# A change to a kernel

A Trainium2 kernel in raw Bass. Each change is traced through the code before it is run; then its result is given, and at the end why.

## The inputs

From the reference program:

~~~python
D_MODEL = 2048
BATCH = 1
SEQ = 256
DEPTH = 2
N_HEADS = 16
HEAD_DIM = D_MODEL // N_HEADS
BRANCH = N_HEADS * HEAD_DIM
PLE_DIM = 256
ROPE_THETA = 10000.0
SB_Q_BLOCK = 128
MOBA_BLOCK = 256
MOBA_TOPK = 3
MOBA_Q_CHUNK = 64
N_A = DEPTH // 2
N_B = DEPTH - N_A
DEEPNORM_ALPHA = (2.0 * DEPTH) ** 0.25
DEEPNORM_BETA = (8.0 * DEPTH) ** -0.25
LN_EPS = 1e-5
NEG_BIG = -1e30
kernel_name = 'yoco_stickbreak_moba_hybrid'
_drawn_inputs = setup_inputs
def setup_inputs(seed: int = 0) -> dict:
    key = jax.random.key(seed)
    ks = jax.random.split(key, 13)
    f32 = jnp.float32
    def nrm(k, shape, scale):
        return jax.random.normal(k, shape, f32) * scale
    return {
        'x': nrm(ks[0], (BATCH, SEQ, D_MODEL), 1.0),
        'p': nrm(ks[1], (DEPTH, BATCH, SEQ, PLE_DIM), 1.0),
        'w_in_a': nrm(ks[2], (N_A, D_MODEL, 4 * BRANCH), D_MODEL ** -0.5),
        'w_out_a': nrm(ks[3], (N_A, BRANCH, D_MODEL), BRANCH ** -0.5 * DEEPNORM_BETA),
        'w_kv': nrm(ks[4], (D_MODEL, 2 * BRANCH), D_MODEL ** -0.5),
        'ln_kv_g': 1.0 + nrm(ks[5], (D_MODEL,), 0.02),
        'ln_kv_b': nrm(ks[6], (D_MODEL,), 0.02),
        'w_in_b': nrm(ks[7], (N_B, D_MODEL, 2 * BRANCH), D_MODEL ** -0.5),
        'w_out_b': nrm(ks[8], (N_B, BRANCH, D_MODEL), BRANCH ** -0.5 * DEEPNORM_BETA),
        'ln_g': 1.0 + nrm(ks[9], (DEPTH, D_MODEL), 0.02),
        'ln_b': nrm(ks[10], (DEPTH, D_MODEL), 0.02),
        'w_ple': nrm(ks[11], (DEPTH, PLE_DIM, D_MODEL), PLE_DIM ** -0.5),
        'w_ple_gate': nrm(ks[12], (DEPTH, D_MODEL, D_MODEL), D_MODEL ** -0.5),
    }
def setup_inputs(seed=0):
    import zlib
    import numpy as np
    out = dict(_drawn_inputs(seed))
    spreads = {}
    factors = {'ln_kv_g': 8.0, 'ln_kv_b': 8.0}
    for name, (base, spread) in spreads.items():
        noise = np.random.default_rng([zlib.crc32(name.encode()), seed]).standard_normal(out[name].shape)
        drawn = base * np.exp(spread * noise) if base else spread * noise
        out[name] = jnp.asarray(drawn.astype(out[name].dtype))
    for name, factor in factors.items():
        out[name] = (out[name] * factor).astype(out[name].dtype)
    return out
~~~

## The kernel

This version passes the check below. Parts that the changes do not touch are left out, as marked.

~~~python
import math
from contextlib import ExitStack
import concourse.bass as bass
import numpy as np
from concourse import mybir
F32 = mybir.dt.float32
F32R = mybir.dt.float32r
BF16 = mybir.dt.bfloat16
ALU = mybir.AluOpType
ACT = mybir.ActivationFunctionType
AX = mybir.AxisListType
P = 128
NEG = -1e30
LN_EPS = 1e-5
COLS = 512
PIECE_K = 2
# ... lines 17 to 19 left out
SQUARE = 32
MOVED = 16 * (P // SQUARE) ** 2
def build(nc, xt, x, pt, w_in_a, w_out_a, w_kv, w_in_b, w_out_b, w_ple, w_ple_gate,
          ln_rows, ln_cols, rope, out):
    D, T = xt.shape
    TT = T // P
    KT = D // P
    DH = P
    HG = COLS // DH
    G = D // COLS
# ... lines 30 to 34 left out
    SC = 3 * P
# ... lines 36 to 65 left out
    with ExitStack() as ctx:
        def sb(name, shape, dt=F32):
            return ctx.enter_context(nc.sbuf_tensor(name, [P, *shape], dt))
        def sem(name):
            return ctx.enter_context(nc.semaphore(name))
# ... lines 71 to 73 left out
        act0 = sb("act0", [2, KT, T], F32R)
        act1 = sb("act1", [2, KT, T], F32R)
# ... lines 76 to 78 left out
        q_parts = nc.alloc_sbuf_tensor_at("q_parts", [P, 2, HG, T], F32R, offset=big1_at)
        k_parts = nc.alloc_sbuf_tensor_at("k_parts", [P, 2, HG, P], F32R, offset=big1_at + 4 * 2 * HG * T)
        sp_parts = nc.alloc_sbuf_tensor_at("sp_parts", [P, 2, 2, 2, SC], F32R, offset=big1_at)
        w_parts = nc.alloc_sbuf_tensor_at("w_parts", [P, 2, 2, 2, T], F32R, offset=big1_at)
        heads = sb("heads", [3 * HG * T + 2 * 2 * SC])
        v_or_z_at = nc.sbuf_base
        v_or_z = sb("v_or_z", [TT, COLS])
        v_parts = nc.alloc_sbuf_tensor_at("v_parts", [P, 2, COLS], F32R, offset=v_or_z_at)
        stage_at = nc.sbuf_base
        stage = sb("stage", [HG * T])
        q1_parts = nc.alloc_sbuf_tensor_at("q1_parts", [P, 2, HG, P], F32R, offset=stage_at)
        v1_parts = nc.alloc_sbuf_tensor_at("v1_parts", [P, 2, COLS], F32R, offset=stage_at)
        ident = sb("ident", [P])
        neg_upper = sb("neg_upper", [P], F32R)
        neg_ones = sb("neg_ones", [P], F32R)
        past = sb("past", [P])
        not_past = sb("not_past", [P], BF16)
        future = sb("future", [P], BF16)
        cos_sin = sb("cos_sin", [2, TT, HALF])
        ln_col = sb("ln_col", [3, 2, KT])
        stats = sb("stats", [TT, G, 6])
        moments = sb("moments", [TT, 2])
        var_eps = sb("var_eps", [TT])
        minus_half = sb("minus_half", [TT])
        rstd = sb("rstd", [TT])
        shift = sb("shift", [TT])
        neg_max = sb("neg_max", [2, 2 * TT])
        row_sum = sb("row_sum", [2, 2 * TT])
        acc = ctx.enter_context(nc.psum_tensor("acc", [P, 4 * COLS], F32))
        aux = ctx.enter_context(nc.psum_tensor("aux", [P, 4 * COLS], F32))
        x2_spill = nc.dram_tensor("x2_spill", [T, D], F32).ap()
        tokens = "p (t n) -> p t n"
        qn, kn, vn_a, zn = (big0[:, i * TT * COLS:(i + 1) * TT * COLS] for i in range(4))
        vn_a = vn_a.rearrange(tokens, t=TT)
        q_scaled = qn.rearrange("p (h t) -> p h t", t=T)
        k_own = kn[:, 0:HG * P].rearrange("p (h t) -> p h t", t=P)
        q_all = big0[:, :].rearrange("p (h t) -> p h t", t=T)
        sz_all = big1[:, :].rearrange("p (h t) -> p h t", t=T)
        x_raw = big1[:, :].rearrange("p (k t) -> p k t", t=T)
        res = [big1[:, :].rearrange(tokens, t=TT), big0[:, :].rearrange(tokens, t=TT)]
        ple = [big0[:, :].rearrange(tokens, t=TT), big1[:, :].rearrange(tokens, t=TT)]
        HT = HG * T
        kT = heads[:, 0:HT].rearrange("p (h t) -> p h t", t=T)
# ... lines 122 to 130 stand in the diff
        def squares(ap):
            return ap.rearrange("p (a x c) -> p x a c", a=NS, c=SQUARE)
        def by_square(ap):
            return ap.rearrange("p h (t a c) -> p (h t) a c", a=NS, c=SQUARE)
        def turned_rows(ap):
# ... lines 136 to 143 stand in the diff
            return w1_parts[:, s, b].rearrange("p h (q a c) -> p (h q) a c", a=NS, c=SQUARE)
        vz_flat = v_or_z.rearrange("p t n -> p (t n)")
        kT_flat, qT_flat, gt_flat = heads[:, 0:HT], heads[:, HT:2 * HT], heads[:, 2 * HT + 4 * SC:]
        kT_x, qT_x, gt_x, stage_x = (squares(ap) for ap in (kT_flat, qT_flat, gt_flat, stage[:, :]))
        sz_a = zn.rearrange("p (h t) -> p h t", t=T)
        rope_tmp = heads[:, 0:HT].rearrange("p (t h d) -> p t h d", t=TT, d=DH)
        roped_out = heads[:, 2 * HT:3 * HT].rearrange("p (t h d) -> p t h d", t=TT, d=DH)
        roped_rows = heads[:, 2 * HT:3 * HT].rearrange(tokens, t=TT)
        stage_kt = stage[:, :].rearrange("p (k t) -> p k t", t=T)
        stage_tn = stage[:, :].rearrange(tokens, t=TT)
        p_raw = stage[:, 0:PIECE_K * T].rearrange("p (k t) -> p k t", t=T)
        neg_upper_raw, neg_ones_raw = stage[:, 0:P], stage[:, P:2 * P]
        k1_parts = act1[:, :, KT - HG:KT, :]
        w1_parts = k1_parts.rearrange("p s (b h) t -> p s b h t", b=2)
        p_act = act0[:, :, KT - PIECE_K:KT, :]
        p_last = act1[:, :, 0:PIECE_K, :]
        LAST_PARTS = ((0, 0, COLS), (1, 0, COLS // 2), (1, COLS // 2, COLS))
        aux_b = aux[:, :].rearrange("p (b n) -> p b n", n=COLS)
        aux_kt = [aux[:, 0:HT].rearrange("p (k t) -> p k t", t=T),
                  aux[:, HT:2 * HT].rearrange("p (k t) -> p k t", t=T)]
        def acc_of(parity):
            if isinstance(parity, int):
                return acc[:, parity * 2 * COLS:(parity + 1) * 2 * COLS].rearrange(tokens, t=TT)
            return acc[:, bass.ts(parity, 2 * COLS)].rearrange(tokens, t=TT)
        def quarter(ap, c):
            return ap[:, HG * c:HG * c + HG] if isinstance(c, int) else ap[:, bass.ds(c * HG, HG)]
        def columns(ap, c):
            return ap[:, :, COLS * c:COLS * c + COLS] if isinstance(c, int) else ap[:, :, bass.ts(c, COLS)]
        def scores_of(b):
            return aux_b[:, 2 * b:2 * b + 2, 0:SC]
        w_landed = [sem(f"dma_w_landed{i}") for i in range(RAWS)]
        x_landed = [sem(f"dma_x_landed{i}") for i in range(PC)]
        x_half_landed = [sem(f"dma_x_half_landed{i}") for i in range(RAWS)]
        w_half_landed = [sem(f"dma_w_half_landed{i}") for i in range(RAWS)]
        x_half_hi = sem("act_x_half_hi")
        w_half_hi = sem("act_w_half_hi")
        x_half_lo = sem("dve_x_half_lo")
# ... lines 181 to 202 left out
        w_ready = sem("act_w_ready")
        sp_hi = sem("act_sp_hi")
        q_hi = sem("act_q_hi")
        k_hi = sem("act_k_hi")
        v_hi = sem("act_v_hi")
        weights_hi = sem("act_weights_hi")
        sz_ready = sem("act_sz_ready")
        ple_evac = sem("act_ple_evac")
        sig_ready = sem("act_sig_ready")
        normed_1 = sem("act_normed_1")
        lo_ready = sem("dve_lo_ready")
        act_ready = sem("dve_operand_ready")
        p_ready = sem("dve_p_ready")
        chunk_evac = sem("dve_chunk_evac")
        tile_0_added = sem("dve_tile_0_added")
        masked = sem("dve_masked")
        sp_raw = sem("dve_sp_raw")
        sp_ready = sem("dve_sp_ready")
        sp_lo = sem("dve_sp_lo")
        q_lo = sem("dve_q_lo")
        k_lo = sem("dve_k_lo")
        v_lo = sem("dve_v_lo")
        weights_lo = sem("dve_weights_lo")
        gated = sem("dve_gated")
        rope_mul = sem("dve_rope_mul")
        roped = sem("dve_roped")
        neg_max_ready = sem("dve_neg_max_ready")
        inv_ready = sem("dve_inv_ready")
        probs_ready = sem("dve_probs_ready")
        stats_done = sem("dve_stats_done")
        moments_done = sem("dve_moments_done")
        var_done = sem("dve_var_done")
        shift_done = sem("dve_shift_done")
        normed_0 = sem("dve_normed_0")
        full_ready = sem("dve_full_ready")
        x2_ready = sem("dve_x2_ready")
        q_moved = sem("dma_q_moved")
# ... lines 240 to 246 stand in the diff
        x2_turned = sem("dve_x2_turned")
        ln_turned = sem("dve_ln_turned")
        piece_used = sem("pe_piece_used")
        tile_0_done = sem("pe_tile_0_done")
        last_ple = sem("pe_last_ple")
        p_kept = sem("act_p_kept")
        last_product = sem("dve_last_product")
        kT_psum = sem("pe_kT_psum")
        scores_ready = sem("pe_scores_ready")
        cum_ready = sem("pe_cum_ready")
        pv_done = sem("pe_pv_done")
        lnT_psum = sem("pe_lnT_psum")
        x2T_psum = sem("pe_x2T_psum")
        block = ctx.enter_context(nc.Block())
        @block.sync
        def _(sp):
            def load(n, r, matrix, j, c):
                rows = matrix[j * PIECE_K * P:(j + 1) * PIECE_K * P, :]
                cols = rows[:, c * COLS:(c + 1) * COLS] if isinstance(c, int) else rows[:, bass.ts(c, COLS)]
                if not isinstance(n, int) or n >= RAWS:
                    sp.wait_ge(lo_ready, n - RAWS + 1)
                sp.dma_start(raw[:, r % RAWS], cols.rearrange("(k p) n -> p k n", p=P)) \
                    .then_inc(w_landed[r % RAWS], 16)
            def load_chunk(n, base, matrix, c):
                for j in range(PC):
                    load(n + j, (base + j) % SPLITS, matrix, j, c)
            wa = w_in_a[0]
            for j in range(RAWS):
                for i, (x_sem, w_sem) in enumerate(((x_half_landed[j], w_half_landed[j]), (x_landed[j], w_landed[j]))):
                    rows = slice((j * PIECE_K + i) * P, (j * PIECE_K + i + 1) * P)
                    sp.dma_start(x_raw[:, PIECE_K * j + i], xt[rows, :]).then_inc(x_sem, 16)
                    if j > 0:
                        sp.dma_start(raw[:, j, i], wa[rows, 0:COLS]).then_inc(w_sem, 16)
            for j in range(RAWS, PC):
                sp.dma_start(x_raw[:, PIECE_K * j:PIECE_K * (j + 1), :],
                             xt[j * PIECE_K * P:(j + 1) * PIECE_K * P, :].rearrange("(k p) t -> p k t", p=P)) \
                    .then_inc(x_landed[j], 16)
# ... lines 284 to 320 left out
        def _(pool):
# ... lines 322 to 347 left out
                    .then_inc(rstd_done, 1)
            pool.wait_ge(act_ready, PC)
            pool.wait_ge(masks_done, 1)
            pool.wait_ge(piece_used, 1)
            load_p(0)
            pool.dma_start(cos_sin[:, :, :, :], rope).then_inc(tables_landed, 16)
            pool.dma_start(ln_col[:, :, :, :], ln_cols).then_inc(tables_landed, 16)
            def exchange(turned, count, dst, src, moved, width=HT // NS):
                pool.wait_ge(turned, count)
                for a in range(NS):
                    for g in range(NS):
                        pool.dma_start(dst[g * SQUARE:(g + 1) * SQUARE, a * width:(a + 1) * width],
                                       src[a * SQUARE:(a + 1) * SQUARE, g * width:(g + 1) * width]) \
                            .then_inc(moved, 16)
            for g in range(G):
                exchange(chunk_evac, g * 4 + 1, qT_flat, qn, q_moved)
                exchange(chunk_evac, g * 4 + 2, kT_flat, kn, k_moved)
                exchange(chunk_evac, g * 4 + 4, gt_flat, zn, z_moved)
            pool.wait_ge(pv_done, 2 * G)
            load_res(0, x)
            pool.wait_ge(act_ready, S_OUT[0] + G)
            load_ln_rows(0)
            inverse_std(0)
            for c in range(G):
                if 0 < c < G - 1:
                    pool.wait_ge(act_ready, S_X2 + c)
                if c < G - 1:
                    exchange(x2_turned, c + 1, stage[:, :], vz_flat, x2_moved)
                pool.wait_ge(x2_ready, c + 1)
                pool.dma_start(x2_spill[:, c * COLS:(c + 1) * COLS].rearrange("(t p) n -> p t n", p=P),
                               columns(res[0], c)).then_inc(x2_spilled, 16)
            inverse_std(1)
            for c in range(G):
                exchange(ln_turned, c + 1, gt_flat, stage[:, :], ln_moved)
                exchange(q_turned, c + 1, qT_flat, kT_flat, q_moved)
            for c in range(G):
                pool.wait_ge(sz_ready, c + G)
                exchange(chunk_evac, c + (C_Z + 1), gt_flat, vz_flat, z_moved)
# ... lines 386 to 399 stand in the diff
            load_ln_rows(1)
            inverse_std(2)
        @block.scalar
        def _(act):
            def split(n, r):
                act.wait_ge(w_landed[r % RAWS], n * 4 + (16 - 4 * (r % RAWS)))
                if not isinstance(n, int) or n >= SPLITS:
                    act.wait_ge(piece_used, n - SPLITS + 1)
                nc.scalar.activation(w_hi[:, r], raw[:, r % RAWS], ACT.Copy).then_inc(hi_ready, 1)
            def pieces(n, base, after=None, count=PC, before=None):
                for j in range(count):
                    for step in (before or {}).get(j, ()):
                        step()
                    if not isinstance(n, int) or n + j + SPLITS < PIECES:
                        split(n + (j + SPLITS), (base + j) % SPLITS)
                    for step in (after or {}).get(j, ()):
                        step()
            def operand_hi(dst, src, c):
                nc.scalar.activation(quarter(dst[:, 0], c), src, ACT.Copy).then_inc(act_hi, 1)
            def copy_qT(k, dst):
                act.wait_ge(q_moved, k * MOVED + MOVED)
                nc.scalar.activation(by_square(dst), qT_x, ACT.Copy, scale=SCALE).then_inc(qT_ready, 1)
            def q_copies(k):
                act.wait_ge(q_moved, k * MOVED + MOVED)
                nc.scalar.activation(by_square(q_scaled), qT_x, ACT.Copy, scale=SCALE).then_inc(qT_ready, 1)
                nc.scalar.activation(by_square(q_parts[:, 0]), qT_x, ACT.Copy, scale=SCALE).then_inc(q_hi, 1)
            def k_copies(k):
                act.wait_ge(k_moved, k * MOVED + MOVED)
                nc.scalar.activation(by_square(k_own), kT_x[:, 1::TT], ACT.Copy).then_inc(kT_ready, 1)
                nc.scalar.activation(by_square(k_parts[:, 0]), kT_x[:, 0::TT], ACT.Copy).then_inc(k_hi, 1)
            def values_hi(k):
                act.wait_ge(piece_used, k * (4 * PC) + 3 * PC)
                nc.scalar.activation(v_parts[:, 0], acc_of(0)[:, 0], ACT.Copy).then_inc(v_hi, 1)
            def stick_weights_hi(k, b):
                act.wait_ge(w_ready, k * 2 + (b + 1))
                act.wait_ge(cum_ready, k * 2 + 2)
                nc.scalar.activation(w_parts[:, 0, b], prob[:, b, :, 0:T], ACT.Copy).then_inc(weights_hi, 1)
            def k_copies_b(k):
                act.wait_ge(kT_psum, k - (G - 1))
                nc.scalar.activation(kT[:, :, 0:P], aux_kt[1][:, :, 0:P], ACT.Copy).then_inc(kT_ready, 1)
                nc.scalar.activation(k1_parts[:, 0], aux_kt[1], ACT.Copy).then_inc(k_hi, 1)
            def queries_hi_b(k):
                nc.scalar.activation(q1_parts[:, 0], quarter(q_all, k - G)[:, :, P:T], ACT.Copy).then_inc(q_hi, 1)
            def values_hi_b(k, n_end):
                act.wait_ge(piece_used, n_end)
                act.wait_ge(scores_ready, k * 2 + 2)
                nc.scalar.activation(v1_parts[:, 0], acc_of(1)[:, 0], ACT.Copy).then_inc(v_hi, 1)
            def exp_abs(k, b):
                act.wait_ge(scores_ready, k * 2 + (b + 1))
                nc.scalar.activation(prob[:, b], scores_of(b), ACT.Abs).then_inc(abs_done, 1)
                act.wait_ge(abs_done, k * 2 + (b + 1))
                nc.scalar.activation(prob[:, b], prob[:, b], ACT.Exp, scale=-1.0).then_inc(exp_done, 1)
            def log_1p(k):
                for b in range(2):
                    act.wait_ge(exp_done, k * 2 + (b + 1))
                    nc.scalar.activation(prob[:, b], prob[:, b], ACT.Ln, bias=1.0).then_inc(ln_done, 1)
            def softplus_hi(k, b):
                act.wait_ge(sp_ready, k * 2 + (b + 1))
                nc.scalar.activation(sp_parts[:, 0, b], prob[:, b], ACT.Copy).then_inc(sp_hi, 1)
            def stick_weights(k, b):
                act.wait_ge(masked, k * 2 + (b + 1))
                nc.scalar.activation(prob[:, b], scores_of(b), ACT.Exp).then_inc(w_ready, 1)
            def silu_z(k, dst):
                act.wait_ge(z_moved, k * MOVED + MOVED)
                nc.scalar.activation(by_square(dst), gt_x, ACT.Silu).then_inc(sz_ready, 1)
            def gated_hi(k, c):
                act.wait_ge(gated, k + 1)
                operand_hi(act1, gt, c)
            def silu_z_group(k):
                act.wait_ge(act_ready, k + S_OUT[0])
                silu_z(k, sz_a)
            def softmax_exp(k, b):
                act.wait_ge(neg_max_ready, (k - G) * 2 + (b + 1))
                for t in range(TT):
                    for h in range(2):
                        lo, hi = (0, P) if t == 0 else (P, SC)
                        i = 2 * t + h
                        last = nc.scalar.activation(prob[:, b, h, lo:hi], aux_b[:, 2 * b + h, lo:hi], ACT.Exp,
                                                    bias=neg_max[:, b, i:i + 1],
# ... lines 479 to 486 stand in the diff
            for j in range(RAWS):
                for i, (x_sem, w_sem, x_done, w_done) in enumerate((
                        (x_half_landed[j], w_half_landed[j], x_half_hi, w_half_hi),
                        (x_landed[j], w_landed[j], act_hi, hi_ready))):
                    act.wait_ge(x_sem, 16)
                    nc.scalar.activation(act0[:, 0, PIECE_K * j + i], x_raw[:, PIECE_K * j + i], ACT.Copy) \
                        .then_inc(x_done, 1)
                    act.wait_ge(w_sem, 16)
                    nc.scalar.activation(w_hi[:, j, i], raw[:, j, i], ACT.Copy).then_inc(w_done, 1)
            for j in range(RAWS, PC):
                act.wait_ge(x_landed[j], 16)
                part = slice(PIECE_K * j, PIECE_K * (j + 1))
                nc.scalar.activation(act0[:, 0, part], x_raw[:, part], ACT.Copy).then_inc(act_hi, 1)
                split(j, j)
            act.wait_ge(consts_done, 12)
            nc.scalar.activation(neg_upper[:, :], neg_upper_raw, ACT.Copy)
            nc.scalar.activation(neg_ones[:, :], neg_ones_raw, ACT.Copy).then_inc(masks_done, 1)
            def after_k(k):
                return {5: [lambda: q_copies(k)]}
            def after_v(k):
                return {4: [lambda: k_copies(k)], 6: [lambda: exp_abs(k, 0)],
                        7: [lambda: values_hi(k), lambda: exp_abs(k, 1), lambda: log_1p(k)]}
            def after_z(k):
                return {0: [lambda: softplus_hi(k, 0)], 1: [lambda: softplus_hi(k, 1)],
                        5: [lambda: stick_weights(k, 0)],
                        6: [lambda: stick_weights(k, 1), lambda: stick_weights_hi(k, 0)],
                        7: [lambda: stick_weights_hi(k, 1)]}
            def gate_group(k):
                return {5: [lambda: silu_z_group(k)], 6: [lambda: gated_hi(k, k)]}
            pieces(0, 0)
            pieces(PC, 0, {3: [lambda: q_copies(0)]})
            with act.Fori(0, G - 1) as g:
                n = g * (4 * PC) + 2 * PC
                pieces(n, 0, after_v(g))
                pieces(n + PC, 0, after_z(g))
                pieces(n + 2 * PC, 0, gate_group(g))
                pieces(n + 3 * PC, 0, after_k(g + 1))
            pieces(N_OUT[0] - 2 * PC, 0, after_v(G - 1))
            pieces(N_OUT[0] - PC, 0, after_z(G - 1))
            def split_p(layer):
                act.wait_ge(p_landed, 16 * (layer + 1))
                act.wait_ge(piece_used, N_OUT[layer])
                nc.scalar.activation(p_act[:, 0], p_raw, ACT.Copy).then_inc(p_hi, 1)
            def ple_out(layer, c):
                act.wait_ge(piece_used, N_PLE[layer] + c + 1)
                src = (aux if c < 2 else acc)[:, (c % 2) * 2 * COLS:(c % 2 + 1) * 2 * COLS]
                nc.scalar.activation(columns(ple[layer], c), src.rearrange(tokens, t=TT), ACT.Copy) \
# ... lines 534 to 541 left out
            def sigmoid_gate(layer, c, parity):
# ... lines 543 to 545 left out
                if layer == 0 and not isinstance(c, int):
                    act.wait_ge(x2_moved, c * MOVED)
                nc.scalar.activation(stage_tn if layer else v_or_z[:, :, :], acc_of(parity), ACT.Sigmoid) \
                    .then_inc(sig_ready, 1)
            def x2_hi(c):
                act.wait_ge(x2_moved, c * MOVED + MOVED)
                nc.scalar.activation(by_square(quarter(act1[:, 0], c)), stage_x, ACT.Copy).then_inc(act_hi, 1)
# ... lines 553 to 555 left out
            def keep_p():
                act.wait_ge(p_ready, LAYERS)
                act.wait_ge(piece_used, N_PLE[1])
                nc.scalar.activation(p_last, p_act.bitcast(F32), ACT.Copy).then_inc(p_kept, 1)
# ... lines 560 to 586 left out
            def normalise_x2(c):
                normalise(1, columns(res[0], c), v_or_z)
# ... lines 589 to 613 left out
        def _(dve):
# ... lines 615 to 633 left out
            def softplus(k, b):
# ... lines 635 to 638 left out
                for h in range(2):
                    diagonal = prob[:, b, h].rearrange("p (s c) -> p s c", c=P)[:, 0:3:2]
                    last = nc.vector.tensor_tensor(diagonal, diagonal,
                                                   past[:, :].unsqueeze(1).broadcast_to((P, 2, P)), ALU.mult)
                last.then_inc(sp_ready, 1)
# ... lines 644 to 663 left out
            def stick_weights_lo(k, b):
                dve.wait_ge(weights_hi, k * 2 + (b + 1))
                nc.vector.tensor_tensor(w_parts[:, 1, b], prob[:, b, :, 0:T], w_parts[:, 0, b].bitcast(F32),
# ... lines 667 to 744 left out
            def statistics(r, c):
                for t in range(TT):
                    s = stats[:, t, c, :] if isinstance(c, int) else stats[:, t, bass.ds(c, 1), :]
                    last = nc.vector.bn_stats(s, r[:, t])
                last.then_inc(stats_done, 1)
            def find_shift(k):
                dve.wait_ge(stats_done, G * (k + 1))
                for t in range(TT):
                    last = nc.vector.bn_aggr(moments[:, t], stats[:, t])
                last.then_inc(moments_done, 1)
# ... lines 755 to 763 left out
            def full_quarter(c, src, which):
                for i in range(HG):
# ... lines 766 to 771 left out
                    last = nc.vector.tensor_scalar(dst, part, g, b, ALU.mult, ALU.add)
                last.then_inc(full_ready, 1)
# ... lines 774 to 793 left out
            def add_ple(layer, c, turn=False):
# ... lines 795 to 798 left out
                gate = stage_tn if layer else v_or_z[:, :, :]
# ... lines 800 to 877 left out
            def normalise_x2(c):
                normalise(columns(res[0], c), v_or_z)
            def turn_normed(c):
                dve.wait_ge(normed_0, c + (G + 1))
                dve.wait_ge(normed_1, c + (G + 1))
                nc.vector.transpose(turned_squares(stage[:, :]), turned_rows(v_or_z)).then_inc(ln_turned, 1)
            def ln_quarter(c):
                dve.wait_ge(ln_moved, c * MOVED + MOVED)
                full_quarter(c, gt_x, LAYERS)
            def ln_lo(c):
                full_lo(c + S_KV, c)
            def z_end(c, parity):
                def earlier_moved():
                    dve.wait_ge(z_moved, c * MOVED + (G * MOVED))
                return {PC - 1: [earlier_moved, lambda: turn_squares(c * PC + (N_Z + PC), parity, vz_flat)]}
            dve.wait_ge(tables_landed, 32)
            pieces(N_Q, N_Q, {2: [last_x2_lo, lambda: find_shift(1), lambda: normalise_x2(0)],
                              4: [lambda: turn_normed(0)]} | q_end(0, 0), before={0: [lambda: x2_lo(G - 2)]})
            with dve.Fori(1, G) as c:
                pieces(c * PC + N_Q, N_Q, {2: [lambda: ln_quarter(c - 1)], 3: [lambda: ln_lo(c - 1), lambda: normalise_x2(c)],
                                           4: [lambda: turn_normed(c)],
                                           6: [lambda: dve.wait_ge(q_moved, c * MOVED + (G * MOVED))]} | q_end(c, c % 2))
            pieces(N_Z, N_Z, {2: [lambda: ln_quarter(G - 1)], 3: [lambda: ln_lo(G - 1)]} | z_end(0, 0))
            for c in range(1, G):
                pieces(c * PC + N_Z, N_Z, z_end(c, c % 2))
            def k_end(n, g):
                return {PC - 1: [lambda: rotate(n + PC, 0),
                                 lambda: rotate_end(g + G, g * 2 + (C_KV + 1))]}
            def row_max(k, b):
                dve.wait_ge(scores_ready, k * 2 + (b + 1))
                mask_scores(k, b, future)
                dve.wait_ge(masked, k * 2 + (b + 1))
                for t, (lo, hi) in enumerate(((0, P), (P, SC))):
                    last = nc.vector.tensor_reduce(out=neg_max[:, b, 2 * t:2 * t + 2],
                                                   in_=aux_b[:, 2 * b:2 * b + 2, lo:hi],
                                                   axis=AX.X, op=ALU.max, negate=True)
                last.then_inc(neg_max_ready, 1)
            def divide(k, b):
                i = (k - G) * 2 + (b + 1)
                dve.wait_ge(probs_raw, i)
                nc.vector.reciprocal(row_sum[:, b], row_sum[:, b]).then_inc(inv_ready, 1)
                dve.wait_ge(inv_ready, i)
                for t, (lo, hi) in enumerate(((0, P), (P, SC))):
                    part = prob[:, b, :, lo:hi]
                    last = nc.vector.tensor_tensor(
                        part, part, row_sum[:, b, 2 * t:2 * t + 2].unsqueeze(2).broadcast_to((P, 2, hi - lo)),
                        ALU.mult)
# ... lines 925 to 935 stand in the diff
                                        q1_parts[:, 0].bitcast(F32), ALU.subtract).then_inc(q_lo, 1)
            def keys_lo_b(k):
                dve.wait_ge(k_hi, k + 1)
                nc.vector.tensor_tensor(k1_parts[:, 1], aux_kt[1], k1_parts[:, 0].bitcast(F32),
                                        ALU.subtract).then_inc(k_lo, 1)
            def values_lo_b(k):
                dve.wait_ge(v_hi, k + 1)
                nc.vector.tensor_tensor(v1_parts[:, 1], acc_of(1)[:, 0], v1_parts[:, 0].bitcast(F32),
# ... lines 944 to 950 stand in the diff
                        4: [lambda: row_max(k, 0)], 5: [lambda: divide(k, 0), lambda: turn_probs(k, 0)],
                        7: [lambda: values_lo_b(k), lambda: evacuate_v(n, 1, v_or_z)]}
            def before_v_b(k):
                return {5: [lambda: row_max(k, 1)], 6: [lambda: divide(k, 1), lambda: turn_probs(k, 1)]}
            def before_k_b(k):
                return {5: [lambda: probs_lo(k, 0), lambda: probs_lo(k, 1)]}
            def gate_b(k):
                return [lambda: gate_group(k, k - G, quarter(sz_all, k - G)),
                        lambda: gated_lo(k, k - G, (k - G) + S_OUT[1])]
            pieces(N_KV, N_KV, {5: [lambda: queries_lo_b(G)]} | k_end(N_KV, 0))
            with dve.Fori(0, G - 1) as g:
                n = g * (2 * PC) + (N_KV + PC)
                pieces(n, N_KV, after_v_b(g + G, n), before=before_v_b(g + G))
                pieces(n + PC, N_KV, {7: gate_b(g + G) + k_end(n + PC, g + 1)[PC - 1]
                                      + [lambda: queries_lo_b(g + (G + 1))]}, before=before_k_b(g + G))
            n = N_OUT[1] - PC
            pieces(n, N_KV, after_v_b(2 * G - 1, n), before=before_v_b(2 * G - 1))
            out_ple_gate(1, {7: gate_b(2 * G - 1)}, before_k_b(2 * G - 1))
        @block.tensor
        def _(pe):
            def piece(n, r, operand, tiles, out_banks, first, final, by_token=False, halves=False, between=None):
                if halves:
                    pe.wait_ge(x_half_lo, n + 1)
                    pe.wait_ge(w_half_lo, n + 1)
                else:
                    pe.wait_ge(lo_ready, n + 1)
                order = [(i, t) for i in range(PIECE_K) for t in range(TT)]
                for i, t in sorted(order, key=lambda it: it[1]) if by_token else order:
                    if halves and (i, t) == (1, 0):
                        pe.wait_ge(act_ready, n + 1)
                        pe.wait_ge(lo_ready, n + 1)
                    hi, lo = (operand[:, s, tiles[i], t * P:(t + 1) * P] for s in range(2))
                    dst = out_banks[:, t]
                    begin, end = first and i == 0, final and i == PIECE_K - 1
                    nc.tensor.matmul(dst, hi, w_hi[:, r, i], start=begin, stop=False)
                    nc.tensor.matmul(dst, hi, w_lo[:, r, i], start=False, stop=False)
                    mm = nc.tensor.matmul(dst, lo, w_hi[:, r, i], start=False, stop=end)
                    if by_token and t == 0 and end:
                        mm.then_inc(tile_0_done, 1)
                        if between:
                            between()
                mm.then_inc(piece_used, 1)
            def chunk(n, base, operand, parity, c, quarters=None, after=None, last=None):
                if not isinstance(c, int) or c >= 2:
                    pe.wait_ge(chunk_evac, c - 1)
                for j in range(PC):
# ... lines 997 to 1002 left out
                    piece(n + j, (base + j) % SPLITS, operand, range(PIECE_K * j, PIECE_K * (j + 1)),
                          acc_of(parity), j == 0, j == PC - 1, by_token=last and j == PC - 1, halves=halves, between=last)
                    for step in (after or {}).get(j, ()):
                        step()
            def transposes(src, dst, signal):
                for i in range(HG):
                    for t in range(TT):
                        mm = nc.tensor.transpose(dst[:, i, t * P:(t + 1) * P], src[:, t, i * P:(i + 1) * P],
                                                 ident[:, :])
                mm.then_inc(signal, 1)
            def three_passes(dst, lhs, rhs, start):
                for i, (a, b) in enumerate(((0, 0), (0, 1), (1, 0))):
                    mm = nc.tensor.matmul(dst, lhs(a), rhs(b), start=start and i == 0, stop=True,
                                          skip_group_check=True)
                return mm
            def key_scores(k, b):
# ... lines 1019 to 1024 left out
                for h in (2 * b, 2 * b + 1):
                    s = aux_b[:, h]
                    three_passes(s[:, 0:T], lambda i, h=h: k_parts[:, i, h], lambda i, h=h: q_parts[:, i, h], True)
                    mm = nc.tensor.matmul(s[:, T:SC], k_own[:, h], q_scaled[:, h, P:T], start=False, stop=True,
                                          skip_group_check=True)
                mm.then_inc(scores_ready, 1)
            def cumulate(k, b):
                pe.wait_ge(sp_lo, k * 2 + (b + 1))
                for i, h in enumerate((2 * b, 2 * b + 1)):
                    s, (hi, lo) = aux_b[:, h], (sp_parts[:, part, b, i] for part in range(2))
                    for dst, lhs, rhs in ((s[:, 0:SC], neg_upper, hi), (s[:, 0:SC], neg_upper, lo),
                                          (s[:, P:T], neg_ones, hi[:, T:SC]), (s[:, P:T], neg_ones, lo[:, T:SC])):
                        mm = nc.tensor.matmul(dst, lhs[:, :], rhs, start=False, stop=True,
                                              skip_group_check=True)
                mm.then_inc(cum_ready, 1)
            def weigh_values(k, b, v_chunk):
# ... lines 1041 to 1044 left out
                for i in range(2):
                    head = slice((2 * b + i) * P, (2 * b + i + 1) * P)
                    o = aux_b[:, 2 * b, i * T:(i + 1) * T]
                    three_passes(o, lambda part: v_parts[:, part, head], lambda part: w_parts[:, part, b, i], i == 0)
                    mm = nc.tensor.matmul(o[:, P:T], vn_a[:, 1, head], prob[:, b, i, T:SC], start=False, stop=True,
                                          skip_group_check=True)
                mm.then_inc(pv_done, 1)
# ... lines 1052 to 1091 left out
            def ple_and_gate(layer):
# ... lines 1093 to 1119 left out
                if layer:
                    c = G - 1
                    chunk(c * PC + n, n, act0, c % 2, c + c0,
                          last=lambda: last_ple_product(LAST_PARTS[0:1]))
                    last_ple_product(LAST_PARTS[1:])
            def last_ple_product(parts):
                r = N_LAST % SPLITS
                pe.wait_ge(lo_ready, N_LAST + 1)
                pe.wait_ge(p_kept, 1)
                for t, lo, hi in parts:
                    bank = LAST_PARTS.index((t, lo, hi))
                    for i in range(PIECE_K):
                        p_hi_t, p_lo_t = (p_last[:, s, i, t * P:(t + 1) * P] for s in range(2))
                        dst = aux_b[:, bank, lo:hi]
                        nc.tensor.matmul(dst, p_hi_t, w_hi[:, r, i, lo:hi], start=i == 0, stop=False)
                        nc.tensor.matmul(dst, p_hi_t, w_lo[:, r, i, lo:hi], start=False, stop=False)
                        mm = nc.tensor.matmul(dst, p_lo_t, w_hi[:, r, i, lo:hi], start=False, stop=i == PIECE_K - 1)
                    mm.then_inc(last_ple, 1)
            def last_x2_turn():
                pe.wait_ge(x2_ready, G)
                transposes(columns(res[0], G - 1), aux_kt[0], x2T_psum)
            out_projection(0, weigh_step(G - 1, C_OUT[0] - 2))
            ple_and_gate(0)
            def k_turn_b(k):
                pe.wait_ge(roped, k + 1)
                pe.wait_ge(gated, k)
                transposes(roped_rows, aux_kt[1], kT_psum)
            def query_scores(k, b):
                pe.wait_ge(kT_ready, k + 1)
                pe.wait_ge(q_group_ready, (k - G) + 1)
                pe.wait_ge(q_lo, k + 1)
                pe.wait_ge(k_lo, k + 1)
                for h in (2 * b, 2 * b + 1):
                    s = aux_b[:, h]
                    nc.tensor.matmul(s[:, 0:P], qT[:, h, 0:P], kT[:, h, 0:P], start=True, stop=True,
                                     skip_group_check=True)
                    mm = three_passes(s[:, P:SC], lambda i, h=h: q1_parts[:, i, h],
                                      lambda i, h=h: k1_parts[:, i, h], False)
                mm.then_inc(scores_ready, 1)
            def weigh_values_b(k, b, v_chunk):
                pe.wait_ge(weights_lo, k * 2 + (b + 1))
                pe.wait_ge(v_lo, k + 1)
                pe.wait_ge(chunk_evac, v_chunk + 1)
                for i in range(2):
# ... lines 1164 to 1170 stand in the diff
            with pe.Fori(1, 2 * G) as c:
                chunk(c * PC + N_Q, N_Q, act1, c % 2, c + C_Q)
            def after_v_b(k):
                return {2: [lambda: k_turn_b(k)], 4: [lambda: query_scores(k, 0)],
                        5: [lambda: query_scores(k, 1)]}
            def after_k_b(k, v_chunk):
                return {6: [lambda: weigh_values_b(k, 0, v_chunk), lambda: weigh_values_b(k, 1, v_chunk)]}
            chunk(N_KV, N_KV, act0, 0, C_KV, quarters=S_KV)
            pe.wait_ge(sz_ready, 2 * G)
            with pe.Fori(0, G - 1) as g:
                n = g * (2 * PC) + (N_KV + PC)
                c = g * 2 + (C_KV + 1)
                chunk(n, N_KV, act0, 1, c, after=after_v_b(g + G))
                chunk(n + PC, N_KV, act0, 0, c + 1, after=after_k_b(g + G, c))
            c = C_OUT[1] - 1
            chunk(N_OUT[1] - PC, N_KV, act0, 1, c, after=after_v_b(2 * G - 1))
            out_projection(1, after_k_b(2 * G - 1, c))
            ple_and_gate(1)
def kernel(x, p, w_in_a, w_out_a, w_kv, ln_kv_g, ln_kv_b, w_in_b, w_out_b, ln_g, ln_b, w_ple, w_ple_gate):
    import concourse.bacc as bacc
    from concourse.bass_utils import run_bass_kernel_spmd
    x, p, ln_g, ln_b, ln_kv_g, ln_kv_b = (np.asarray(a) for a in (x, p, ln_g, ln_b, ln_kv_g, ln_kv_b))
    depth, _, seq, d = p.shape[0], p.shape[1], x.shape[1], x.shape[2]
    tiles = d // P
    half = P // 2
    inv_freq = np.float32(10000.0) ** (-np.arange(half, dtype=np.float32) / np.float32(half))
    angle = np.arange(seq, dtype=np.float32)[:, None] * inv_freq[None, :]
    rope = np.stack([np.cos(angle), np.sin(angle)]).astype(np.float32)
    by_feature = np.stack([np.stack([ln_g[0], ln_b[0]]), np.stack([ln_g[1], ln_b[1]]),
                           np.stack([ln_kv_g, ln_kv_b])])
    arrays = {
        "xt": np.ascontiguousarray(x[0].T),
        "x": np.ascontiguousarray(x[0]),
        "pt": np.ascontiguousarray(p[:, 0].transpose(0, 2, 1)),
        "w_in_a": np.asarray(w_in_a), "w_out_a": np.asarray(w_out_a), "w_kv": np.asarray(w_kv),
        "w_in_b": np.asarray(w_in_b), "w_out_b": np.asarray(w_out_b), "w_ple": np.asarray(w_ple),
        "w_ple_gate": np.asarray(w_ple_gate),
# ... lines 1208 to 1219 left out
~~~

## The check

Each version is built for the chip and then run in the instruction-level simulator with its race detector on. The run must end, and the outputs must be finite and agree with the reference within bounds. A version can fail by a data race, a semaphore race, a deadlock, NaN or inf, wrong values, a read of memory that it has not written, or a refusal by the build. The simulator fills memory that was never written with NaN and refuses most reads of bytes that still belong to an earlier tile.

## Change 1, to the kernel above

~~~diff
--- before.py
+++ after.py
@@ -122,9 +122,9 @@
         qT = heads[:, HT:2 * HT].rearrange("p (h t) -> p h t", t=T)
         prob = heads[:, 2 * HT:2 * HT + 4 * SC].rearrange("p (b h c) -> p b h c", b=2, c=SC)
         gt = heads[:, 2 * HT + 4 * SC:].rearrange("p (h t) -> p h t", t=T)
-        PW = 4 * SC // (P // SQUARE)
-        probs_turned = heads[:, 0:4 * SC]
-        probs_moved = heads[:, 2 * HT:2 * HT + 4 * SC]
+        PW = 2 * SC // (P // SQUARE)
+        probs_turned = [heads[:, b * 2 * SC:(b + 1) * 2 * SC] for b in range(2)]
+        probs_moved = [heads[:, 2 * HT + b * 2 * SC:2 * HT + (b + 1) * 2 * SC] for b in range(2)]
         gain = heads[:, 0:D]
         offset = heads[:, D:2 * D]
         NS = P // SQUARE
@@ -136,8 +136,7 @@
             return ap.rearrange("p t (h b c) -> p t h b c", b=NS, c=SQUARE)
         def turned_squares(ap):
             return ap.rearrange("p (b h t c) -> p t h b c", b=NS, h=HG, t=TT)
-        probs_turned_x = probs_turned.rearrange("p (a x c) -> p x a c", a=NS, c=SQUARE)
-        probs_moved_x = probs_moved.rearrange("p (a x c) -> p x a c", a=NS, c=SQUARE)
+        probs_turned_x, probs_moved_x = ([squares(ap) for ap in aps] for aps in (probs_turned, probs_moved))
         def probs_rows(b, lo, hi):
             return prob[:, b, :, lo:hi].rearrange("p h (s a c) -> p h s a c", a=NS, c=SQUARE)
         def early_keys(s, b):
@@ -240,7 +239,7 @@
         k_moved = sem("dma_k_moved")
         z_moved = sem("dma_z_moved")
         x2_moved = sem("dma_x2_moved")
-        p_moved = sem("dma_probs_moved")
+        p_moved = [sem(f"dma_probs_moved{b}") for b in range(2)]
         p_turned = sem("dve_probs_turned")
         ln_moved = sem("dma_ln_moved")
         q_turned = sem("dve_q_turned")
@@ -386,14 +385,16 @@
             pool.wait_ge(qT_ready, 2 * G)
             for g in range(G):
                 if g > 0:
-                    exchange(p_turned, g, probs_moved, probs_turned, p_moved, PW)
-                    pool.wait_ge(p_moved, g * MOVED)
+                    for b in range(2):
+                        exchange(p_turned, 2 * g - 1 + b, probs_moved[b], probs_turned[b], p_moved[b], PW)
+                        pool.wait_ge(p_moved[b], g * MOVED)
                 nc.gpsimd.tensor_copy(qT[:, :, 0:P], quarter(q_all, g)[:, :, 0:P]).then_inc(q_group_ready, 1)
             pool.wait_ge(q_group_ready, G)
             pool.wait_ge(q_lo, 2 * G)
             pool.wait_ge(x2_spilled, 16 * G)
             load_res(1, x2_spill)
-            exchange(p_turned, G, probs_moved, probs_turned, p_moved, PW)
+            for b in range(2):
+                exchange(p_turned, 2 * G - 1 + b, probs_moved[b], probs_turned[b], p_moved[b], PW)
             pool.wait_ge(pv_done, 4 * G)
             load_p(1)
             pool.wait_ge(act_ready, S_OUT[1] + G)
@@ -479,8 +480,8 @@
                                                     accum_out=row_sum[:, b, i:i + 1])
                 last.then_inc(probs_raw, 1)
             def probs_hi(k, b):
-                act.wait_ge(p_moved, (k - G) * MOVED + MOVED)
-                nc.scalar.activation(early_keys(0, b), probs_moved_x[:, 4 * b:4 * b + 4], ACT.Copy) \
+                act.wait_ge(p_moved[b], (k - G) * MOVED + MOVED)
+                nc.scalar.activation(early_keys(0, b), probs_moved_x[b][:, 0:4], ACT.Copy) \
                     .then_inc(weights_hi, 1)
             for i, w_sem in enumerate((w_half_landed[0], w_landed[0])):
                 act.dma_start(raw[:, 0, i], w_in_a[0][i * P:(i + 1) * P, 0:COLS]).then_inc(w_sem, 16)
@@ -925,11 +926,10 @@
                 last.then_inc(probs_ready, 1)
             def turn_probs(k, b):
                 dve.wait_ge(probs_ready, (k - G) * 2 + (b + 1))
-                nc.vector.transpose(probs_turned_x[:, 4 * b:4 * b + 4].rearrange("p (h q) a c -> p h q a c", q=2),
+                nc.vector.transpose(probs_turned_x[b][:, 0:4].rearrange("p (h q) a c -> p h q a c", q=2),
                                     probs_rows(b, 0, T))
-                last = nc.vector.transpose(probs_turned_x[:, 8 + 2 * b:10 + 2 * b], probs_rows(b, T, SC)[:, :, 0])
-                if b == 1:
-                    last.then_inc(p_turned, 1)
+                nc.vector.transpose(probs_turned_x[b][:, 4:6], probs_rows(b, T, SC)[:, :, 0]) \
+                    .then_inc(p_turned, 1)
             def queries_lo_b(k):
                 dve.wait_ge(q_hi, k + 1)
                 nc.vector.tensor_tensor(q1_parts[:, 1], quarter(q_all, k - G)[:, :, P:T],
@@ -944,7 +944,7 @@
                                         ALU.subtract).then_inc(v_lo, 1)
             def probs_lo(k, b):
                 dve.wait_ge(weights_hi, k * 2 + (b + 1))
-                nc.vector.tensor_tensor(early_keys(1, b), probs_moved_x[:, 4 * b:4 * b + 4],
+                nc.vector.tensor_tensor(early_keys(1, b), probs_moved_x[b][:, 0:4],
                                         early_keys(0, b).bitcast(F32), ALU.subtract).then_inc(weights_lo, 1)
             def after_v_b(k, n):
                 return {2: [lambda: keys_lo_b(k)],
@@ -1164,7 +1164,7 @@
                     head = slice((2 * b + i) * P, (2 * b + i + 1) * P)
                     o = aux_b[:, 2 * b, i * T:(i + 1) * T]
                     three_passes(o, lambda part: v1_parts[:, part, head], lambda part: w1_parts[:, part, b, i], i == 0)
-                    mm = nc.tensor.matmul(o[:, P:T], v_or_z[:, 1, head], probs_moved_x[:, 8 + 2 * b + i], start=False,
+                    mm = nc.tensor.matmul(o[:, P:T], v_or_z[:, 1, head], probs_moved_x[b][:, 4 + i], start=False,
                                           stop=True, skip_group_check=True)
                 mm.then_inc(pv_done, 1)
             chunk(N_Q, N_Q, act1, 0, C_Q, quarters=S_X2, after={2: [last_x2_turn]})
~~~

### Trace

1. Hunks in order.
 - `PW`, `probs_turned`, `probs_moved`: one 4*SC strip each becomes two 2*SC strips in `heads`.
 - `probs_turned_x`, `probs_moved_x`: lists of `squares` views.
 - `p_moved`: a list of two semaphores, one more than before.
 - Pool: an exchange per b, with `p_turned` targets 2g-1+b and 2G-1+b.
 - `probs_hi`: waits `p_moved[b]`, reads squares 0:4.
 - `turn_probs`: writes squares 0:4 and 4:6 of strip b, and increments `p_turned` for every b.
 - `probs_lo` and the late matmul: re-indexed to `[b][:, 0:4]` and `[b][:, 4 + i]`.

2. Numbers. HG = 512/128 = 4, T = 256, HT = 1024, SC = 384, NS = 4, G = 4, MOVED = 16*16 = 256. `kT` is columns 0:1024, `qT` 1024:2048, `prob` 2048:3584, `gt` 3584:4608. `probs_turned[0]` is 0:768 and `[1]` is 768:1536. `probs_moved[0]` is 2048:2816 and `[1]` is 2816:3584. `prob` is laid out "(b h c)" with a b-stride of 768, so `probs_moved[b]` covers exactly `prob[:, b]`. PW = 768/4 = 192. No SBUF is added.

3. Shapes. `squares` on 768 columns gives a=4, x=6, c=32. Squares 0:4 split as h=2, q=2, giving [2,2,4,32]; `probs_rows(b, 0, T)` is h=2, s=2, a=4, c=32. Squares 4:6 give [2,4,32]; `probs_rows(b, T, SC)[:, :, 0]` is [2,4,32]. `early_keys` is [4,4,32] and meets [:, 0:4]. `probs_moved_x[b][:, 4 + i]` is [4,32], 128 columns for `o[:, P:T]`. `squares` and `NS` are defined above their new use, and the generator of two lists unpacks into two names. Operands keep their engines: DVE transposes SBUF to SBUF, and PE reads F32 SBUF.

4. Does the exchange still move the right blocks? Column a*192 + x*32 + c of the strip holds column block a of square x. `exchange` copies partitions a*32.., columns g*192.. to partitions g*32.., columns a*192... With the 32x32 transposes done locally, block (a, g) goes to (g, a) for all six squares. In strip b, squares 0 and 1 belong to head 0, 2 and 3 to head 1, and 4 and 5 are the late blocks of heads 0 and 1. `early_keys` flattens "(h q)" in the same order, and the late matmul takes 4+i for head i. The values agree.

5. `p_turned` counts. Each k increments twice: k=G gives 1 and 2, k=G+1 gives 3 and 4, k=2G-1 gives 7 and 8. The pool at g=1 waits 1, then 2; at g=2, 3 then 4; at g=3, 5 then 6; finally 2G-1 = 7 and 8. Each target names its own turn. The increment sits on the second transpose of b, behind the first in one DVE queue, which the Trainium skill calls strict FIFO.

6. `p_moved[b]` counts. Sixteen DMAs of 16 give 256 per k per b. The pool waits g*256 (256, 512, 768). ACT waits (k-G)*256+256: 256 for k=4, 1024 for k=7, where the final exchange supplies the fourth 256. Can increments of the next k fill an earlier count? The next exchange of that b is issued only after the pool's own `pool.wait_ge(p_moved[b], g * MOVED)`, so a target is met only by full completions. The Trainium skill warns about two in-flight streams sharing a DMA semaphore; here b=0 and b=1 have one each, and that matters at the end, where both exchanges are in flight without a pool wait on `p_moved` between them.

7. Does turning b=0 destroy `kT` or `qT` that `query_scores(k, 1)` still reads? `turn_probs(k, 0)` writes 0:768, which contains `kT` of head 2 (512:640), read by scores b=1. DVE order: after piece 4, `row_max(k, 0)`; before piece 5, `row_max(k, 1)` with `dve.wait_ge(scores_ready, k * 2 + (b + 1))`, so 2k+2; only then, after piece 5, `divide(k, 0)` and `turn_probs(k, 0)`. All four heads' scores are complete by then. `turn_probs(k, 1)` writes 768:1536 (head 3 of `kT`, heads 0 and 1 of `qT`) later still.

8. The early exchange is the new overlap: DMAs for b=0 run while DVE divides and turns b=1 and ACT may still exponentiate b=1. DMA reads are in 0:768 and DVE's turn writes in 768:1536. DMA writes are in 2048:2816 and the b=1 work in `prob` is in 2816:3584. In the old interleaved strips such an overlap would have collided; here the ranges are disjoint. Was `prob[:, 0]` fully consumed? Its last readers are the two transposes of b=0, behind `p_turned` = 2g-1. Its last writer, `divide(k, 0)`, precedes them through `probs_ready`.

9. Pool's next query copy. `qT[:, :, 0:P]` for g writes 1024:1152 and 1280:1408, inside `probs_turned[1]`. Both passes of the `for b` loop, including the wait on `p_moved[1]`, precede `nc.gpsimd.tensor_copy`, so the exchange has read its source. Scores of the earlier k are finished by step 7.

10. The wait of `probs_hi(k, 0)` no longer covers b=1's turn. It writes `k1_parts` memory through `early_keys`. `p_moved[0]` implies `p_turned` 2(k-G)+1, which follows `row_max(k, 1)`, hence all reads of `k1_parts` by `query_scores`. The b halves of `w1_parts` are separate.

11. `weigh_values_b(k, 0)` can likewise start earlier. It writes `aux_b[:, 0]`, bank 0. ACT's `softmax_exp(k, 0)` has finished with banks 0 and 1 before `probs_ready`, and b=1's scores are in banks 2 and 3. DVE's masking and maxima are earlier. The b=1 weighing writes bank 2 behind `weights_lo` 2k+2, hence behind the b=1 turn. The late operand `probs_moved_x[b][:, 4 + i]` has landed, because `weights_lo` follows `weights_hi`, which follows the full `p_moved[b]`.

12. Reuse at the next k. `rope_tmp` (0:1024) and `roped_out` (2048:3072) are rewritten in `k_end` after piece 7. `probs_lo` for both b runs before piece 5 of that chunk, so both `p_moved` counts are full and the DMA reads are over. PE's late reads must end before `roped_out`; `gate_b` comes first in that list, but `gate_group`'s waits are left out and unaltered by the diff. At the end, `pool.wait_ge(pv_done, 4 * G)` precedes `load_ln_rows(1)`.

13. Deadlock. The pool now waits for `p_moved[0]` before issuing b=1's exchange. That wait needs only DMAs already issued, and `turn_probs(k, 1)` needs nothing from the pool beyond `q_group_ready` of the same k, already given. ACT's wait in `probs_hi(k, 0)` no longer needs b=1's turn, and the one in `probs_hi(k, 1)` needs both turns as before. No cycle appears in the printed lines; ACT's placement of `probs_hi` is left out and unchanged.

14. Weighing. Geometry, counts and block order agree, and no printed use still treats `p_moved` as a single semaphore. The riskiest new access is the b=0 exchange overwriting 2048:2816 while b=1 is in progress; it is closed by `heads[:, 2 * HT + b * 2 * SC:2 * HT + (b + 1) * 2 * SC]` matching `prob[:, b]`, with the `p_turned` increment for each b. The forecast is a pass; the remaining doubt lies in the left-out lines.

Verdict before the run: it passes the check (chance of passing: 90 in 100).

### Result

The version passed the check.

## Why change 1 passed

A near version failed with a semaphore race:

~~~text
SemaphoreRace: Activation (I-2956) waits for semaphore $188 dma_probs_moved >= 256, which can be met by Pool (I-1449) (incremented it to 16), Pool (I-1450) (incremented it to 32), Pool (I-1451) (incremented it to 48), Pool (I-1452) (incremented it to 64), Pool (I-1453) (incremented it to 80), Pool (I-1454) (incremented it to 96), Pool (I-1455) (incremented it to 112), Pool (I-1456) (incremented it to 128), Pool (I-1457) (incremented it to 144), Pool (I-1458) (incremented it to 160), Pool (I-1459) (incremented it to 176), Pool (I-1460) (incremented it to 192), Pool (I-1461) (incremented it to 208), Pool (I-1462) (incremented it to 224), Pool (I-1463) (incremented it to 240), Pool (I-1464) (in [cut]
~~~

From that version to this one:

~~~diff
--- before.py
+++ after.py
@@ -240,5 +240,5 @@
         z_moved = sem("dma_z_moved")
         x2_moved = sem("dma_x2_moved")
-        p_moved = sem("dma_probs_moved")
+        p_moved = [sem(f"dma_probs_moved{b}") for b in range(2)]
         p_turned = sem("dve_probs_turned")
         ln_moved = sem("dma_ln_moved")
@@ -387,6 +387,6 @@
                 if g > 0:
                     for b in range(2):
-                        exchange(p_turned, 2 * g - 1 + b, probs_moved[b], probs_turned[b], p_moved, PW)
-                    pool.wait_ge(p_moved, 2 * g * MOVED)
+                        exchange(p_turned, 2 * g - 1 + b, probs_moved[b], probs_turned[b], p_moved[b], PW)
+                        pool.wait_ge(p_moved[b], g * MOVED)
                 nc.gpsimd.tensor_copy(qT[:, :, 0:P], quarter(q_all, g)[:, :, 0:P]).then_inc(q_group_ready, 1)
             pool.wait_ge(q_group_ready, G)
@@ -395,5 +395,5 @@
             load_res(1, x2_spill)
             for b in range(2):
-                exchange(p_turned, 2 * G - 1 + b, probs_moved[b], probs_turned[b], p_moved, PW)
+                exchange(p_turned, 2 * G - 1 + b, probs_moved[b], probs_turned[b], p_moved[b], PW)
             pool.wait_ge(pv_done, 4 * G)
             load_p(1)
@@ -481,5 +481,5 @@
                 last.then_inc(probs_raw, 1)
             def probs_hi(k, b):
-                act.wait_ge(p_moved, (k - G) * (2 * MOVED) + (b + 1) * MOVED)
+                act.wait_ge(p_moved[b], (k - G) * MOVED + MOVED)
                 nc.scalar.activation(early_keys(0, b), probs_moved_x[b][:, 0:4], ACT.Copy) \
                     .then_inc(weights_hi, 1)
~~~

The change issues one exchange per b. Both exchanges can be in flight, so the danger is a completion count that mixes the two.

In the near version both exchanges raised one `p_moved`. Pool waited for `2 * g * MOVED` only after issuing both, while ACT's `probs_hi` waited for `(k - G) * (2 * MOVED) + (b + 1) * MOVED`. For k = G, b = 0 that is 256, the value in the message for `dma_probs_moved`. The printed list starts with Pool I-1449 and runs to I-1464, sixteen DMAs of 16. It is cut there, but increments of b = 1's DMAs likely follow. Some of those could complete the 256 while a block of b = 0 is still missing.

Here `p_moved` is a list and ACT waits `(k - G) * MOVED + MOVED` on `p_moved[b]`. Pool's `pool.wait_ge(p_moved[b], g * MOVED)` keeps the next k's exchange of that b from being issued before the earlier one has landed. Every target therefore needs all its own DMAs. At the end both exchanges can overlap, but on separate semaphores.

The rule comes from the message and from the Trainium skill's DMA page: DMAs in flight that share a semaphore can fill each other's count. The near version was not run on a chip; the skill measured stale reads from this pattern on trn2.

The trace in hindsight. The forecast was right. Step 6 decided it: 256 per k and b, the Pool wait before that b's next exchange, and one semaphore per b for the final pair. The near version's message bears on the shared semaphore alone.

The recounts hold: `p_turned` targets 1 to 8, `p_moved[b]` targets 256 to 1024, strips 0:768 and 768:1536.

Step 12 leaned on `gate_group`'s left-out waits, and step 13 on ACT's left-out placement of `probs_hi`. The pass settles both for the checker only.

To carry over. When one DMA exchange is split into parts that may be in flight together, check that each part that a wait counts without the others has its own completion semaphore, and that its next round is issued only after the earlier round's full count.
